# A change to a kernel

A Trainium2 kernel in Tile. Each change is traced through the code before it is run; then its result is given, and at the end why.

## The inputs

From the reference program:

~~~python
D_MODEL = 1024
BATCH = 1
SEQ = 512
DEPTH = 1
CHUNK = 64
MIX_WIDTH = D_MODEL
CONV_WIDTH = MIX_WIDTH // 2
CONV_HEADS = 8
CONV_K = 3
POOL_WIDTH = MIX_WIDTH - CONV_WIDTH
POOL_WINDOWS = (2, 4, 8, 16)
POOL_GROUPS = len(POOL_WINDOWS)
POOL_GW = POOL_WIDTH // POOL_GROUPS
IN_PROJ = 3 * CONV_WIDTH + POOL_WIDTH
N_GROUPS = 4
EXPERTS_PER_GROUP = 8
TOP_K_EXPERTS = 2
D_EXPERT = D_MODEL // 4
PLE_DIM = 256
LN_EPS = 1e-5
DEEPNORM_ALPHA = (2.0 * DEPTH) ** 0.25
DEEPNORM_BETA = (8.0 * DEPTH) ** -0.25
kernel_name = "hybrid_conv_pool_hmoe_deepnorm_block"
_drawn_inputs = setup_inputs
def setup_inputs(seed: int = 0) -> dict:
    key = jax.random.key(seed)
    ks = jax.random.split(key, 26)
    f32 = jnp.float32
    nrm = lambda k, shape, s: (jax.random.normal(k, shape, f32) * s)
    E = EXPERTS_PER_GROUP
    return {
        "x": nrm(ks[0], (BATCH, SEQ, D_MODEL), 1.0),
        "p": nrm(ks[1], (DEPTH, BATCH, SEQ, PLE_DIM), 1.0),
        "ln_in_g": 1.0 + nrm(ks[2], (D_MODEL,), 0.02),
        "ln_in_b": nrm(ks[3], (D_MODEL,), 0.02),
        "w_in": nrm(ks[4], (DEPTH, D_MODEL, IN_PROJ), D_MODEL ** -0.5),
        "conv_w": nrm(ks[5], (DEPTH, CONV_K, CONV_WIDTH), CONV_K ** -0.5),
        "conv_b": nrm(ks[6], (DEPTH, CONV_WIDTH), 0.02),
        "pool_w": nrm(ks[7], (DEPTH, POOL_GROUPS, POOL_GW, POOL_GW), POOL_GW ** -0.5),
        "pool_scale": 1.0 + nrm(ks[8], (DEPTH, POOL_WIDTH), 0.02),
        "w_out": nrm(ks[9], (DEPTH, MIX_WIDTH, D_MODEL), MIX_WIDTH ** -0.5 * DEEPNORM_BETA),
        "ln1_g": 1.0 + nrm(ks[10], (DEPTH, D_MODEL), 0.02),
        "ln1_b": nrm(ks[11], (DEPTH, D_MODEL), 0.02),
        "w_rg": nrm(ks[12], (DEPTH, D_MODEL, N_GROUPS), D_MODEL ** -0.5),
        "b_rg": nrm(ks[13], (DEPTH, N_GROUPS), 0.01),
        "w_re": nrm(ks[14], (DEPTH, N_GROUPS, D_MODEL, E), D_MODEL ** -0.5),
        "b_re": nrm(ks[15], (DEPTH, N_GROUPS, E), 0.01),
        "w_gate": nrm(ks[16], (DEPTH, N_GROUPS, E, D_MODEL, D_EXPERT), D_MODEL ** -0.5),
        "w_up": nrm(ks[17], (DEPTH, N_GROUPS, E, D_MODEL, D_EXPERT), D_MODEL ** -0.5),
        "w_down": nrm(ks[18], (DEPTH, N_GROUPS, E, D_EXPERT, D_MODEL), D_EXPERT ** -0.5 * DEEPNORM_BETA),
        "w_pg": nrm(ks[19], (DEPTH, D_MODEL, D_MODEL), D_MODEL ** -0.5),
        "b_pg": nrm(ks[20], (DEPTH, D_MODEL), 0.02),
        "w_ple": nrm(ks[21], (DEPTH, PLE_DIM, D_MODEL), PLE_DIM ** -0.5 * DEEPNORM_BETA),
        "ln2_g": 1.0 + nrm(ks[22], (DEPTH, D_MODEL), 0.02),
        "ln2_b": nrm(ks[23], (DEPTH, D_MODEL), 0.02),
    }
def setup_inputs(seed=0):
    import zlib
    import numpy as np
    out = dict(_drawn_inputs(seed))
    spreads = {}
    factors = {'conv_b': 5.587,
     'pool_scale': 6.178,
     'b_rg': 31.277,
     'b_re': 17.923,
     'b_pg': 29.514,
     'ln2_g': 8.036,
     'ln2_b': 8.24,
     'ln_in_b': 3.905}
    for name, (base, spread) in spreads.items():
        noise = np.random.default_rng([zlib.crc32(name.encode()), seed]).standard_normal(out[name].shape)
        drawn = base * np.exp(spread * noise) if base else spread * noise
        out[name] = __import__('jax').numpy.asarray(drawn.astype(out[name].dtype))
    for name, factor in factors.items():
        out[name] = (out[name] * factor).astype(out[name].dtype)
    return out
~~~

## The kernel

This version passes the check below. Parts that the changes do not touch are left out, as marked.

~~~python
import numpy as np
from contextlib import ExitStack
import concourse.bass as bass
import concourse.tile as tile
from concourse import mybir
from concourse.bass import ds
from concourse._compat import with_exitstack
F32 = mybir.dt.float32
F32R = mybir.dt.float32r
BF16 = mybir.dt.bfloat16
F16 = mybir.dt.float16
U32 = mybir.dt.uint32
I32 = mybir.dt.int32
AF = mybir.ActivationFunctionType
OP = mybir.AluOpType
AX = mybir.AxisListType
PSUM = bass.MemoryType.PSUM
DRAM = bass.MemoryType.DRAM
P = 128
T = 512
NC = T // P
D = 1024
KD = D // P
E = 32
EPG = 8
NG = 4
F = 256
CK = 3
WINDOWS = (2, 4, 8, 16)
ALPHA = 2.0 ** 0.25
EPS = 1e-5
NST = 4
SEQ = 'qhpqhpqpppp'
_Q = [tuple((18 + 4 * i + j, 32) for j in range(4)) for i in range(3)]
_H = [((4, 96), (30, 32)), ((5, 96), (31, 32))]
_P = [((6 + 2 * i, 64), (7 + 2 * i, 64)) for i in range(6)]
ORDER_S = [((0, 64), (1, 64)), ((2, 64), (3, 64))] + [{"q": _Q, "h": _H, "p": _P}[k].pop(0) for k in SEQ]
def _layout():
    slots, cap, g0 = [], {}, {}
    def slot(*lanes):
        s = len(slots)
        q, out = 0, []
        for r, w in lanes:
            cap[r], g0[r] = w, s * P + q
            while w:
                m = 64 if (w >= 64 and q % 64 == 0) else 32
                out.append((q, m, r))
                q += m
                w -= m
        slots.append(out)
    for lanes in ORDER_S:
        slot(*lanes)
    return slots, [cap[r] for r in range(E)], [g0[r] for r in range(E)]
SLOTS, CAP, G0 = _layout()
NS = len(SLOTS)
NOV = 8
# ... lines 57 to 64 left out
NPAR = _n
NPA = _c["lb"].stop
ROWS = ("ln_in_g", "ln_in_b", "ln1_g", "ln1_b", "ln2_g", "ln2_b", "b_pg")
BIG = 8192.0
# ... lines 69 to 83 left out
    key = np.array([2.0 ** 23 - 2.0 ** 16 * e if e < NST else 32 - e for e in range(E)])
# ... lines 85 to 90 left out
    rows = np.stack([f(k).reshape(-1) for k in ROWS])
# ... lines 92 to 113 left out
def block_kernel(ctx: ExitStack, tc: tile.TileContext, I, out):
    nc = tc.nc
    V, A, G, PE, SP = nc.vector, nc.scalar, nc.gpsimd, nc.tensor, nc.sync
    const = ctx.enter_context(tc.tile_pool(name="const", bufs=1))
    p1 = ctx.enter_context(tc.tile_pool(name="p1", bufs=1))
    small = ctx.enter_context(tc.tile_pool(name="small", bufs=1))
    ps = ctx.enter_context(tc.tile_pool(name="ps", bufs=1, space=PSUM))
    dram = ctx.enter_context(tc.tile_pool(name="dram", bufs=1, space=DRAM))
    ctx.enter_context(tc.manual_schedule())
    _pi = [0]
    banks = {"u": [0, 1, 2, 3], "t": [4, 5, 6, 7]}
    def pst(tag, nm="", shape=(P, 512), dt=F32):
        _pi[0] += 1
        banks[tag].append(banks[tag].pop(0))
        return ps.tile(list(shape), dt, tag=f"b{banks[tag][-1]}", name=f"{tag}{_pi[0]}_{nm}")
    def sm(nm, *shape, dt=F32, tag=None, bufs=1):
        return small.tile([P, *shape], dt, tag=tag or nm, bufs=bufs, name=nm)
    def s32(nm, *shape, dt=F32):
        return small.tile([E, *shape], dt, tag=nm, name=nm)
    def tmp(tag, bufs, shape, nm, dt=F32):
        return p1.tile(shape, dt, tag=tag, bufs=bufs, name=nm)
    par = const.tile([P, NPAR], F32, name="par")
    C = {k: par[:, v] for k, v in _c.items()}
    idn = C["ident"]
    tok = const.tile([P, NC, D], F32, name="tok")
    wrt = const.tile([P, KD, 40], F32, name="wrt")
    ob = const.tile([P, P], BF16, name="ob")
    ub = const.tile([P, P], BF16, name="ub")
    onr = const.tile([P, P], F32R, name="onr")
    onf = onr.bitcast(F32)
    eps_t = const.tile([P, 1], F32, name="eps_t")
    sgn = const.tile([P, 1], F32, name="sgn")
    h1d = dram.tile([1 + T, D], F32, name="h1d")
    SLOT = {}
    def mm3(o, lh, ll, rh, rl, start, stop):
        PE.matmul(o, lh, rh, start=start, stop=False)
        PE.matmul(o, lh, rl, start=False, stop=False)
        PE.matmul(o, ll, rh, start=False, stop=stop)
    stt_, mvt, rst, nmt = {}, {}, {}, {}
    def ln_part(key, src, h, n=2):
        if h == 0:
            stt_[key] = sm(f"st{key}", n, 6, tag=f"st{n}", bufs=4)
        V.bn_stats(stt_[key][:, h, :], src[:, h * (D // n):(h + 1) * (D // n)])
    def ln_var(key):
        mvt[key] = sm(f"mv{key}", 2, tag="mv", bufs=4)
        V.bn_aggr(mvt[key], stt_[key])
        rst[key] = sm(f"rs{key}", 1, tag="rs", bufs=4)
        A.activation(rst[key], mvt[key][:, 1:2], AF.Sqrt, bias=eps_t)
    def ln_rs(key):
        V.reciprocal(rst[key], rst[key])
    def ln_nm(key):
        nmt[key] = sm(f"nm{key}", 1, tag="nm", bufs=4)
        V.tensor_scalar(nmt[key], mvt[key][:, 0:1], rst[key], -1.0, OP.mult, OP.mult)
    raws, wsp = {}, {}
    def load_raw(n, parts=1):
        raws[n] = tmp(f"raw{n % 2}", 1, [P, 2, D], f"raw_{n}")
        if n < 8:
            src = I["win"][ORDER[n]]
        else:
            src = I["wout"][n - 8].rearrange("p (j k) n -> p j (k n)", j=2)
        for j in range(parts):
            js = slice(j * 2 // parts, (j + 1) * 2 // parts)
            SP.dma_start(raws[n][:, js, :], src[:, js, :])
    def split(n, js=(0, 1), eng=None, mid=None):
        if n not in wsp:
            if n < 10:
# ... lines 180 to 198 left out
    ORDER = [4, 2, 0, 6, 7, 5, 3, 1]
# ... lines 200 to 222 left out
    warm = sm("warm", 1)
# ... lines 224 to 233 left out
    def norm0(c):
        if c < 2:
            lo, hi = tok[:, c, 0:512], tok[:, c, 512:D]
            A.activation(lo, lo, AF.Identity, bias=nmt[c], scale=rst[c])
            G.tensor_scalar(hi, hi, rst[c], nmt[c], OP.mult, OP.add)
        else:
            G.tensor_scalar(tok[:, c, :], tok[:, c, :], rst[c], nmt[c], OP.mult, OP.add)
    def tr0(half):
        hps[half] = [pst("t", f"h{half}") for _ in range(4)]
        for c in range(2):
            for k in range(KD):
                PE.transpose(hps[half][k // 2][:, (k % 2) * 256 + c * P:(k % 2) * 256 + (c + 1) * P],
                             tok[:, 2 * half + c, k * P:(k + 1) * P], idn)
    fulls = {}
    def full0(half, kk):
        fulls[half, kk] = tmp(("cv", "ct")[kk % 2], 2, [P, 2, 256], f"full{half}{kk}")
        for i in range(2):
            src, dst = hps[half][kk][:, i * 256:(i + 1) * 256], fulls[half, kk][:, i, :]
            g, b = C["lg"][:, 2 * kk + i:2 * kk + i + 1], C["lb"][:, 2 * kk + i:2 * kk + i + 1]
            if i == 0:
                A.activation(dst, src, AF.Identity, bias=b, scale=g)
            else:
                V.tensor_scalar(dst, src, g, b, OP.mult, OP.add)
    def split0(half, kk):
        sl = slice(half * 256, half * 256 + 256)
        A.copy(hTh2[kk][:, :, sl], fulls[half, kk])
        (G if kk % 2 else V).tensor_sub(hTl2[kk][:, :, sl], fulls[half, kk], hTh2[kk][:, :, sl].bitcast(F32))
    ups = {}
    def umm(n, j, half, ks):
        if (n, j) not in ups:
            ups[n, j] = pst("u", f"u{n}{j}")
        o = ups[n, j]
        ns = slice(0, 512) if half is None else slice(half * 256, half * 256 + 256)
        h, l = wsp[n]
        for k in ks:
            kn = slice(k * P, (k + 1) * P)
            mm3(o[:, ns], h[j][:, kn], l[j][:, kn], hTh[k][:, ns], hTl[k][:, ns], k == 0, k == KD - 1)
# ... lines 271 to 322 left out
    yTl = [tmp(f"yl{i}", 1, [P, KD, 256], f"yTl{i}", F32R) for i in range(2)]
    def put_y(k, full):
        for i in range(2):
            f = full[:, i * 256:(i + 1) * 256]
            A.copy(yTh[i][:, k, :], f)
            V.tensor_sub(yTl[i][:, k, :], f, yTh[i][:, k, :].bitcast(F32))
# ... lines 329 to 346 left out
    def pool_b(g):
        o = pst("t", f"pw{g}")
        PE.matmul(o, poolw[:, g, :], pm[g], start=True, stop=True)
        fy.reverse()
        full = fy[0]
        V.tensor_scalar_mul(full, o, C["psc"][:, g:g + 1])
        put_y(4 + g, full)
# ... lines 354 to 377 left out
    def residual0():
        for j in range(2):
            A.mul(bc[:, j, :], bc[:, j, :], ALPHA)
        for c in range(NC):
            G.tensor_mul(tok[:, c, :], tok[:, c, :], bc[:, 0, :])
            G.tensor_add(tok[:, c, :], tok[:, c, :], bc[:, 1, :])
        bc1 = tmp("bc", 1, [P, 2, D], "bc1")
        for j in range(2):
            SP.dma_start(bc1[:, j, :], I["rows"][2 + j:3 + j].broadcast_to([P, D]))
        return bc1
    wrg, rbb = const.tile([P, KD, 40], F32, name="wrg"), const.tile([P, 40], F32, name="rbb")
    b1r = {}
    def router_prep(kk):
        for k in range(4 * kk, 4 * kk + 4):
            G.tensor_scalar(wrg[:, k, :], wrt[:, k, :], C["l1g"][:, k:k + 1], 0.0, OP.mult, OP.add)
        b1r[kk] = tmp("full", 2, [P, 4, 40], f"b1r{kk}")
        ks = slice(4 * kk, 4 * kk + 4)
        G.tensor_tensor(b1r[kk], wrt[:, ks, :], C["l1b"][:, ks].unsqueeze(2).broadcast_to([P, 4, 40]), OP.mult)
    def router_bias(kk):
        if kk == 0:
            b1r["p"] = pst("t", "rb")
        for k in range(4):
            PE.matmul(b1r["p"][:, 0:40], onf, b1r[kk][:, k, :], start=(kk + k == 0), stop=(kk == 1 and k == 3))
        if kk == 1:
            V.tensor_tensor(rbb, b1r["p"][:, 0:40], C["rb"], OP.add)
    ple = {}
    def ple_bias():
        raw, hi = tmp("vp", 1, [34, 512], "bpgr"), tmp("pm", 1, [34, 512], "bpgh", F32R)
        r = tmp("rw", 1, [34, 512], "bpg", F32R)
        for h in range(2):
            hs = slice(32 * h, 32 * h + 2)
            b, bh, one2 = raw[hs, :], hi[hs, :], idn[hs, 32 * h + 1:32 * h + 2]
            SP.dma_start(b, I["rows"][6:7, h * 512:(h + 1) * 512].broadcast_to([2, 512]))
            G.tensor_scalar(sgn[hs, :], one2, -2.0, 1.0, OP.mult, OP.add)
            G.tensor_copy(bh, b)
            G.tensor_scalar(b, b, one2, 0.0, OP.mult, OP.add)
            G.tensor_scalar(bh.bitcast(F32), bh.bitcast(F32), sgn[hs, :], 0.0, OP.mult, OP.add)
            G.tensor_add(r[hs, :], b, bh.bitcast(F32))
            ple["b", h] = r[hs, :]
    def ple_loads():
        ple["pT"] = [tmp(("vp", "pm")[k], 1, [P, T], f"pT{k}") for k in range(2)]
        for k in range(2):
            SP.dma_start(ple["pT"][k], I["pT"][:, k, :])
    def ple_loads2(j):
        ple["w", j] = tmp("sp", 2, [P, 2, 256], f"wple{j}")
        SP.dma_start(ple["w", j], I["wple"][j])
    pend = []
    for n in range(8):
        b = ORDER[n]
        for j in range(2):
            if n == 1:
                umm(n, j, 1, range(KD))
            elif n > 1:
                umm(n, j, None, range(KD))
            while pend and (n >= 6 or len(pend) > 1):
                pend.pop(0)()
            if j == 0 and n >= 1:
                split(n + 1, (0,))
                split(n + 1, (1,), G if n < 3 else V)
                load_raw(n + 3)
            u = ups[n, j]
            if b >= 6:
                g = 2 * (b - 6) + j
                pool_a(g, u)
                pend.append(lambda g=g: pool_b(g))
            else:
                conv_epi(b, 2 * (b % 2) + j, u)
        if n in (2, 4):
            router_prep(n // 2 - 1)
        if n == 2:
            bc1 = residual0()
        if n in (4, 6):
            router_bias(n // 2 - 2)
        if n == 5:
            ple_bias()
        if n == 7:
            ple_loads()
            ple_loads2(0)
            ple_loads2(1)
    pieces = [("pg", 0, 0)]
    for s, lanes in enumerate(SLOTS):
        rs = list(dict.fromkeys(r for _, _, r in lanes))
        for j in range(3):
            if s == NS - 1 and j in HALVES:
                pieces += [("half", r, j) for r in rs] + [("rest", r, j) for r in rs]
            else:
                pieces += [("x", r, j) for r in rs]
        if s in PG_AFTER:
            pieces.append(("pg", 1 + PG_AFTER.index(s), 0))
    free = ["ra0"]
    W = {}
    regs = {}
    clk, ready = {"pe": 0.0, "dma": -2.0}, {}
    def pump(n=99, eng=SP):
        while pieces and n and (free or pieces[0][0] == "rest"):
            n -= 1
            kind, r, j = pieces[0]
            if kind != "pg" and r >= NST and "eid" not in regs:
                return
            pieces.pop(0)
            if "eid" in regs:
                clk["dma"] = max(clk["dma"], clk["pe"] + 1.5) + (2.92 if kind in ("pg", "x") else 1.46)
            if kind == "rest":
                SP.dma_start(W["x", r, j][0][:, 1024:], I["wx"][ds(regs[r], 1), j, :, 1024:].rearrange("o p n -> p (o n)"))
                ready["x", r, j] = clk["dma"] + 2.0
                continue
            tag = free.pop(0)
            w = tmp(tag, 1, [P, 2048], f"w_{kind}{r}_{j}")
            if kind == "pg":
                eng.dma_start(w, I["wpg"][r])
            elif r < NST:
                eng.dma_start(w, I["wx"][r, j])
            else:
                if r not in regs:
                    regs[r] = SP.value_load(regs["eid"][r:r + 1, 0:1], min_val=0, max_val=E - 1)
                n_ = 2048 if kind == "x" else 1024
                SP.dma_start(w[:, 0:n_], I["wx"][ds(regs[r], 1), j, :, 0:n_].rearrange("o p n -> p (o n)"))
            key = (kind if kind == "pg" else "x", r, j)
            W[key] = (w, tag)
            ready[key] = clk["dma"] + 2.0
    bc2, ytags = [], []
    def done(*keys):
        for k in keys:
            tag = W.pop(k)[1]
            if tag == "bc" and len(pieces) < 16:
                bc2.append(tmp("bc", 1, [P, 2, D], "bc2"))
            elif k[0] == "x" and not ytags:
                ytags.append(tag)
            else:
                free.append(tag)
        pump()
    lrow = {}
    def last_load():
        for i, tag in enumerate(("vp", "pm", "sp", "sp")):
            lrow[i] = tmp(tag, 2 if tag == "sp" else 1, [1, 512], f"row2{i}")
            SP.dma_start(lrow[i], I["rows"][4 + i // 2:5 + i // 2, (i % 2) * 512:(i % 2) * 512 + 512])
    def last_rows():
        if not bc2:
            bc2.append(tmp("bc", 1, [P, 2, D], "bc2"))
        for i in range(4):
            G.partition_broadcast(bc2[0][:, i // 2, (i % 2) * 512:(i % 2) * 512 + 512], lrow[i])
    h1T = tmp("h1T", 1, [P, KD, T], "h1T")
    korder = [0, 1, 4, 5, 6, 7, 2, 3]
    def wout(c, j, mid=None):
        o = pst("u", f"o{c}{j}")
        h, l = wsp[8 + j]
        i, cs = c // 2, slice((c % 2) * P, (c % 2 + 1) * P)
        for n, k in enumerate(korder):
            if mid and n == 2:
                mid()
            kn = slice((k % 4) * 256, (k % 4 + 1) * 256)
            mm3(o[:, 0:256], yTh[i][:, k, cs], yTl[i][:, k, cs], h[k // 4][:, kn], l[k // 4][:, kn], n == 0, n == KD - 1)
        js = slice(j * 256, (j + 1) * 256)
        def add():
            V.tensor_add(tok[:, c, js], tok[:, c, js], o[:, 0:256])
            ln_part(f"1{c}", tok[:, c, :], j, 4)
        return add
    def ln1(c):
        key = f"1{c}"
        ln_var(key)
        ln_rs(key)
        for h in range(2):
            hs = slice(h * 512, (h + 1) * 512)
            V.tensor_scalar(tok[:, c, hs], tok[:, c, hs], mvt[key][:, 0:1], rst[key], OP.subtract, OP.mult)
    xnT = {}
    def tr1(c):
        for kk in range(2):
            pt = pst("t", f"tr{c}{kk}")
            for k in range(4):
                PE.transpose(pt[:, k * P:(k + 1) * P], tok[:, c, (4 * kk + k) * P:(4 * kk + k + 1) * P], idn)
            xnT[c, kk] = fy[kk].rearrange("p (k t) -> p k t", t=P)
            (A.copy if kk == 0 else V.tensor_copy)(xnT[c, kk], pt.rearrange("p (k t) -> p k t", t=P))
    def h1t(c):
        for k in range(KD):
            A.activation(h1T[:, k, c * P:(c + 1) * P], xnT[c, k // 4][:, k % 4, :], AF.Identity,
                         bias=C["l1b"][:, k:k + 1], scale=C["l1g"][:, k:k + 1])
    def affine1(c, eng=G):
        G.tensor_mul(tok[:, c, :], tok[:, c, :], bc1[:, 0, :])
        G.tensor_add(tok[:, c, :], tok[:, c, :], bc1[:, 1, :])
        eng.dma_start(h1d[1 + c * P:1 + (c + 1) * P, :], tok[:, c, :])
    def scale1(c):
        G.tensor_scalar(tok[:, c, :], tok[:, c, :], ALPHA, 0.0, OP.mult, OP.add)
    L = sm("L", NC, 40)
# ... lines 561 to 564 left out
    def router(c):
        rps[c] = pst("t", f"lg{c}")
        for k in range(KD):
            PE.matmul(rps[c][:, 0:40], xnT[c, k // 4][:, k % 4, :], wrg[:, k, :], start=(k == 0), stop=(k == KD - 1))
# ... lines 569 to 571 left out
        og, sel, es, oe = sm("og", NG), sm("sel", NG, EPG), sm("es", EPG), sm("oe", 2, EPG)
# ... lines 573 to 589 left out
        st = {}
        def emb(k):
            if k == 0:
                st["z"] = pst("u" if j == 0 and c >= 2 else "q", f"pg{j}{c}")
                if c % 2 == 0:
                    sgp[j] = tmp("ct", 2, [P, 2, 256], f"sgp{j}{c}")
                st["s"] = sgp[j][:, c % 2, :]
            PE.matmul(st["z"][:, 256:512], ple["pT"][k][:, cs], ple["w", j][:, k, :], start=(k == 0), stop=(k == 1))
# ... lines 598 to 605 left out
            def add():
                V.tensor_mul(st["s"], st["z"][:, 256:512], st["s"])
                G.tensor_add(tok[:, c, js], tok[:, c, js], st["s"])
# ... lines 609 to 619 left out
    def there():
        if not quanta:
            return False
        j = quanta[0][0]
        return j == 0 or (("pg", j, 0) in W and max(ready["pg", j, 0], ready.get(("w", j), 0)) < clk["pe"])
    def fill(n):
        while n > 0 and quanta and (n > 500 or there()):
            quanta.pop(0)[1]()
            clk["pe"] += 0.43
            n -= 1
    def fill_until(*keys):
        t, n = max(ready[k] for k in keys), 0
        while there() and clk["pe"] + 0.43 * LEAN < t and n < MAXF:
            fill(1)
            n += 1
        clk["pe"] = max(clk["pe"], t)
# ... lines 636 to 644 left out
    G.tensor_copy(ub, C["utri"])
# ... lines 646 to 660 left out
        add = wout(c, 3, (lambda: router(2)) if c == 3 else None)
# ... lines 662 to 722 left out
    def bcE(a):
        return a.unsqueeze(1).broadcast_to([P, NC, E])
# ... lines 725 to 728 left out
    def lists(gp, iotas, ns, nm, oq):
        V.tensor_tensor(gq.rearrange("p (i c) e -> p i c e", i=2), A12,
                        gp.unsqueeze(1).broadcast_to([P, 2, NC, E]), OP.mult)
        gi, si = sm("gi", 2 * NC, 1, dt=I32), sm("si", 2 * NC, 1, dt=I32)
        with nc.allow_low_precision(reason="whole numbers"):
            V.tensor_reduce(gi, gq, AX.X, OP.add)
        V.tensor_scalar(si, gi, 7, None, OP.arith_shift_right)
        V.tensor_scalar(gi, gi, 127, None, OP.bitwise_and)
        oq = oq.rearrange("p (a q) -> p a q", q=P)
        V.tensor_tensor(oq, C["iota"][:, 0:P].unsqueeze(1).broadcast_to([P, 2 * NC, P]),
                        gi.broadcast_to([P, 2 * NC, P]), OP.is_equal)
        osl = sm("osl", 2 * NC, ns, dt=F16, tag="osl")
        V.tensor_tensor(osl, iotas.unsqueeze(1).broadcast_to([P, 2 * NC, ns]),
                        si.broadcast_to([P, 2 * NC, ns]), OP.is_equal)
        r = sm("r0", 2, NC, ns, dt=F16)
        V.tensor_tensor(r, osl.rearrange("p (i c) s -> p i c s", i=2),
                        C["tok1"].unsqueeze(1).unsqueeze(3).broadcast_to([P, 2, NC, ns]), OP.mult)
        tp = pst("t", f"tab{nm}")
        for a in range(2 * NC):
            PE.matmul(tp[:, 0:ns], oq[:, a, :], r[:, a // NC, a % NC, :], start=(a == 0), stop=(a == 2 * NC - 1))
        idx, tkf = sm("idx" + nm, ns, dt=I32), sm("tkf" + nm, ns)
        V.tensor_copy(idx, tp[:, 0:ns])
        V.tensor_scalar(tkf, tp[:, 0:ns], -1.0, None, OP.add)
        return oq, osl, idx, tkf
    def slot_weights(oq, osl, ns, nm, ob_):
        tp = pst("t", f"wt{nm}")
        ob_ = ob_.rearrange("p (a q) -> p a q", q=P)
        V.tensor_copy(ob_, oq)
        for j in range(3):
            r3 = sm(f"r3{j}", 2 * NC, ns, dt=BF16, tag=f"r{(j + 1) % 3}")
            V.tensor_tensor(r3, osl, wparts[j].rearrange("p i c -> p (i c)").unsqueeze(2).broadcast_to(
                [P, 2 * NC, ns]), OP.mult)
            for a in range(2 * NC):
                PE.matmul(tp[:, 0:ns], ob_[:, a, :], r3[:, a, :], start=(j == 0 and a == 0),
                          stop=(j == 2 and a == 2 * NC - 1))
        wsl = sm("wsl" + nm, ns)
        V.tensor_copy(wsl, tp[:, 0:ns])
        return wsl
    xgs, xTs, gps, ohs, acts, aTs, ys = {}, {}, {}, {}, {}, {}, {}
    def gather(s, idx, i, dst=None):
        xgs[s] = tmp(f"x{s % 2}", 1, [P, D], f"xg{s}") if dst is None else dst
        clk["dma"] += 1.46
        G.indirect_dma_start(out=xgs[s], out_offset=None, in_=h1d,
                             in_offset=bass.IndirectOffsetOnAxis(ap=idx[:, i:i + 1], axis=0),
                             bounds_check=T, oob_is_err=False)
    def xtr(s, dst=None):
        xTs[s] = tmp("x2", 1, [P, KD, P], f"xT{s}") if dst is None else dst
        for kk in range(2):
            pt = pst("t", f"xt{s}{kk}")
            for k in range(4):
                PE.transpose(pt[:, k * P:(k + 1) * P], xgs[s][:, (4 * kk + k) * P:(4 * kk + k + 1) * P], idn)
            A.copy(xTs[s][:, 4 * kk:4 * kk + 4, :], pt.rearrange("p (k t) -> p k t", t=P))
    def gate_up(s, lanes, kh, mid=None):
        if kh == 0:
            gps[s] = pst("g" if s < NS else "q", f"gu{s}")
        g = gps[s]
        for k in range(4 * kh, 4 * kh + 4):
            if mid and k % 4 == 2:
                mid()
            for q, m, r in lanes:
                PE.matmul(g[q:q + m, :], xTs[s][:, k, q:q + m],
                          W["x", r, kh][0][:, (k % 4) * 512:(k % 4 + 1) * 512],
                          start=(k == 0), stop=(k == KD - 1), tile_position=(0, q))
        clk["pe"] += 3.45
        done(*[("x", r, kh) for r in dict.fromkeys(r for _, _, r in lanes)])
    def act(s, wsl, tkf, i, oh=None):
        g = gps[s]
        sa = tmp("ct", 2, [P, 2, F], f"sa{s}")
        A.activation(sa[:, 0, :], g[:, 0:F], AF.Sigmoid)
        V.tensor_mul(sa[:, 0, :], g[:, 0:F], sa[:, 0, :])
        V.scalar_tensor_tensor(sa[:, 1, :], g[:, F:2 * F], wsl[:, i:i + 1], sa[:, 0, :], OP.mult, OP.mult)
        acts[s] = sa
        ohs[s] = tmp("cv", 2, [P, T], f"oh{s}", F32R) if oh is None else oh
        V.tensor_scalar(ohs[s], C["iota"], tkf[:, i:i + 1], None, OP.is_equal)
    def atr(s):
        pt = pst("t", f"at{s}")
        for c in range(2):
            PE.transpose(pt[:, c * P:(c + 1) * P], acts[s][:, 1, c * P:(c + 1) * P], idn)
        aTs[s] = tmp("full", 2, [P, 2, P], f"aT{s}")
        A.copy(aTs[s], pt[:, 0:2 * P].rearrange("p (c t) -> p c t", t=P))
    def down(s, lanes, y2=None):
        if y2 is None:
            y2 = tmp(ytags[0] if s < NS - 1 else tl[2], 1, [P, 2, D], f"y{s}", F32R)
        yh, yl = y2[:, 0, :], y2[:, 1, :]
        if s == NS - 1:
            yp = [pst("t", f"y{s}{h}") for h in range(2)]
            order = [(0, 0), (0, 1), (1, 0), (1, 1)]
        else:
            yp = [pst("u", f"y{s}{h}") for h in range(2)]
            order = [(0, 0), (1, 0), (0, 1), (1, 1)]
        for c, h in order:
            hs = slice(h * 512, (h + 1) * 512)
            for q, m, r in lanes:
                PE.matmul(yp[h][q:q + m, :], aTs[s][:, c, q:q + m],
                          W["x", r, 2][0][:, c * D + h * 512:c * D + (h + 1) * 512],
                          start=(c == 0), stop=(c == 1), tile_position=(0, q))
            if c == 0:
                continue
            if s == NS - 1 and h == 1:
                add_rows(s, ZO[0], (0,))
                residual(ZO[2])
            A.copy(yh[:, hs], yp[h])
            V.tensor_sub(yl[:, hs], yp[h], yh[:, hs].bitcast(F32))
            ys[s] = (yh, yl)
        clk["pe"] += 3.6
        done(*[("x", r, 2) for r in dict.fromkeys(r for _, _, r in lanes)])
    def scatter(s, cs=range(NC), mid=None):
        yh, yl = ys[s]
        for c in cs:
            for h in range(2):
                if mid and h:
                    mid()
                hs = slice(h * 512, (h + 1) * 512)
                o = pst("u", f"sc{s}{c}{h}")
                PE.matmul(o, ohs[s][:, c * P:(c + 1) * P], yh[:, hs], start=True, stop=False)
                PE.matmul(o, ohs[s][:, c * P:(c + 1) * P], yl[:, hs], start=False, stop=True)
                V.tensor_add(tok[:, c, hs], tok[:, c, hs], o)
            clk["pe"] += 0.88
    eid = s32("eid", 1, dt=I32)
    G.tensor_copy(eid, ef)
    A.copy(warm[0:E, :], ef)
    pump(99, A)
    regs["eid"] = eid
    pump(PUMPS[2])
    oq, osl, idx, tkf = lists(gp, C["iota"][:, 0:NS], NS, "m", oqm)
    gather(0, idx, 0)
    gather(1, idx, 1)
    pump()
    scale1(2)
    scale1(3)
    gx, wt, dd, dn = sm("gx", NC, NG), sm("wt", 2, NC), sm("dd", NC, 1), sm("dn", NC, 1)
    gsum = sm("gsum", NC, 1)
    V.tensor_tensor(gx, L[:, :, 0:NG], mg[:, :, 0:1].broadcast_to([P, NC, NG]), OP.subtract)
    V.tensor_tensor(dd, me[:, :, 1:2], me[:, :, 0:1], OP.subtract)
    A.activation(gx, gx, AF.Exp)
    A.activation(dd, dd, AF.Exp)
    V.tensor_reduce(gsum, gx, AX.X, OP.add)
    V.reciprocal(gsum, gsum)
    V.tensor_scalar(dn, dd, 1.0, None, OP.add)
# ... lines 868 to 870 left out
    V.tensor_tensor(wt[:, 1, :].unsqueeze(2), dd, dn, OP.mult)
    wparts = [sm(f"wp{j}", 2, NC, dt=BF16) for j in range(3)]
    for j in range(3):
        V.tensor_copy(wparts[j], wt)
        if j < 2:
            V.tensor_tensor(wt, wt, wparts[j], OP.subtract)
    fill(FILL[5])
    xtr(0)
    wsl = slot_weights(oq, osl, NS, "m", oqb)
    for add in hold[1:]:
        add()
    hold.clear()
    free.append("mx")
    pump()
    gate_up(0, SLOTS[0], 0)
    fill(len(quanta) - 3 * 10 * NC)
    gate_up(0, SLOTS[0], 1)
    ov, ui, u = s32("ov", 1), s32("ui", 1, dt=I32), s32("u", 1, dt=BF16)
    nov_t = small.tile([1, 1], I32, tag="nov", name="nov")
    def units():
        capp, capb = pst("t", "cap"), s32("capb", 1, dt=BF16)
        V.tensor_copy(capb, C["capcol"][0:E, :])
        PE.matmul(capp[0:E, 0:1], roT, capb, start=True, stop=True)
        V.tensor_tensor(ov, cnt, capp[0:E, 0:1], OP.subtract)
        V.tensor_scalar(ui, ov, 0.0, 31.0, OP.max, OP.add)
        V.tensor_scalar(ui, ui, 5, None, OP.arith_shift_right)
        V.tensor_copy(u, ui)
    def units_sum():
        nvp = pst("t", "nov")
        PE.matmul(nvp[0:1, 0:1], u, ob[0:E, 0:1], start=True, stop=True)
        V.tensor_copy(nov_t, nvp[0:1, 0:1])
    def overflow():
        nov = nc.values_load(nov_t[0:1, 0:1], min_val=0, max_val=E)
        with tc.If(nov > 0):
            ocp, orp, eop = pst("t", "offc"), pst("t", "offr"), pst("u", "eov")
            scr = tmp("h1T", 1, [P, 2048], "scr")
            oho = tmp("rw", 1, [P, T], "oho", F32R)
            y2o = tmp(free.pop(0), 1, [P, 2, D], "y2o", F32R)
            fa, fb = scr[:, 0:512], scr[0:E, 512:640].bitcast(BF16)
            base, go = fa[:, 0:E], fa[:, P:P + NC * E].rearrange("p (c e) -> p c e", e=E)
            ur, om, om2 = fb[:, 0:P], fb[:, P:P + E], fb[:, P + E:P + 2 * E]
            off, offe, ec = s32("off", 1), s32("offe", 1), s32("ec", 1, dt=BF16)
            PE.matmul(ocp[0:E, 0:1], ub[0:E, 0:E], u, start=True, stop=True)
            V.tensor_copy(off, ocp[0:E, 0:1])
            V.tensor_tensor(offe, off, u, OP.add)
            V.tensor_scalar(om, C["iota"][0:E, 0:E], off, None, OP.is_ge)
            V.tensor_scalar(om2, C["iota"][0:E, 0:E], offe, None, OP.is_lt)
            V.tensor_tensor(om, om, om2, OP.mult)
            V.tensor_copy(ec, C["ecol"][0:E, :])
            PE.matmul(eop[0:E, 0:1], om, ec, start=True, stop=True)
            eov = s32("eov", 1, dt=I32)
            V.tensor_copy(eov, eop[0:E, 0:1])
            V.tensor_copy(ur, u.broadcast_to([E, P]))
            PE.matmul(orp[:, 0:E], ur, ub[0:E, 0:E], start=True, stop=True)
            V.scalar_tensor_tensor(base, orp[:, 0:E], 32.0, ends, OP.mult, OP.subtract)
            V.tensor_scalar(go, gp, BIG, 2.0 * BIG, OP.is_lt, OP.mult)
            V.tensor_tensor(go, go, gp, OP.add)
            V.tensor_tensor(go, go, bcE(base), OP.add)
            V.tensor_scalar(go, go, -BIG, None, OP.add)
            oqo, oslo, idxo, tkfo = lists(go, C["iota"][:, 0:NOV], NOV, "o", scr[:, 1024:1536].bitcast(F16))
            wslo = slot_weights(oqo, oslo, NOV, "o", scr[:, 1536:2048].bitcast(BF16))
            def quad(j):
                s = NS + j
                lanes = [(32 * l, 32, ("v", j, l)) for l in range(4)]
                ev = [SP.value_load(eov[4 * j + l:4 * j + l + 1, 0:1], min_val=0, max_val=E - 1) for l in range(4)]
                def load(i):
                    for l in range(4):
                        tag = free.pop(0)
                        w = tmp(tag, 1, [P, 2048], f"w_v{j}{l}_{i}")
                        SP.dma_start(w, I["wx"][ds(ev[l], 1), i].rearrange("o p n -> p (o n)"))
                        W["x", ("v", j, l), i] = (w, tag)
                gather(s, idxo, j, tmp(f"x{(NS - 2) % 2}", 1, [P, D], f"xg{s}"))
                xtr(s, scr[:, 0:D].rearrange("p (k t) -> p k t", t=P))
                for kh in range(2):
                    load(kh)
                    gate_up(s, lanes, kh)
                act(s, wslo, tkfo, j, oho)
                atr(s)
                load(2)
                down(s, lanes, y2o)
                scatter(s)
                if j + 1 < NOV:
                    with tc.If(nov > 4 * (j + 1)):
                        quad(j + 1)
            quad(0)
    zs, tsp = {}, {}
    def split_tok(c, eng):
        hs, ls = tsp["h"][:, c, :], tsp["l", c // 2][:, c % 2, :]
        A.copy(hs, tok[:, c, :])
        eng.tensor_sub(ls, tok[:, c, :], hs.bitcast(F32))
        tsp[c] = (hs, ls)
    def zadd(c, h, lhs, rows, last=False):
        first = (c, h) not in zs
        if first:
            zs[c, h] = pst("z", f"z{c}{h}")
        for i in range(2):
            PE.matmul(zs[c, h], lhs, rows[i][:, h * 512:(h + 1) * 512], start=first and i == 0, stop=last and i == 1)
    def residual(c, hs=(0, 1)):
        for h in hs:
            zadd(c, h, tsp["id"], tsp[c])
    def add_rows(s, c, hs=(0, 1)):
        for h in hs:
            zadd(c, h, ohs[s][:, c * P:(c + 1) * P], ys[s], s == NS - 1)
    def end_mid():
        add_rows(NS - 2, ZO[0])
        add_rows(NS - 2, ZO[1])
    clk["pe"] = 8.0
    for s in range(NS):
        lanes = SLOTS[s]
        rs = list(dict.fromkeys(r for _, _, r in lanes))
        end = s == NS - 1
        if end:
            fill(999)
            last_load()
            tl = [free.pop(0) for _ in range(3)]
            overflow()
            banks["z"] = [6, 7, 3, 1, 2, 0]
            tsp["id"] = tmp("full", 2, [P, P], "idr", F32R)
            A.copy(tsp["id"], idn)
            tsp["h"] = tmp("h1T", 1, [P, NC, D], "tokh", F32R)
            for i in range(2):
                tsp["l", i] = tmp(tl[i], 1, [P, 2, D], f"tokl{i}", F32R)
            for i, eng in enumerate((V, G, G, V)):
                split_tok(ZO[i], eng)
            last_rows()
        if s:
            fill_until(*[("x", r, 0) for r in rs])
            gate_up(s, lanes, 0)
            if not end:
                scatter(s - 1, (0, 1))
            else:
                residual(ZO[0])
            fill_until(*[("x", r, 1) for r in rs])
            gate_up(s, lanes, 1, end_mid if end else None)
        act(s, wsl, tkf, s)
        if s + 2 < NS:
            gather(s + 2, idx, s + 2)
        if end:
            residual(ZO[1])
            add_rows(s - 1, ZO[2], (0,))
            atr(s)
            add_rows(s - 1, ZO[2], (1,))
        else:
            xtr(s + 1)
            if s:
                scatter(s - 1, (2,))
            else:
                fill(FILL0)
            atr(s)
            clk["pe"] += 1.2
            if s:
                scatter(s - 1, (3,), lambda: fill(MIDF))
        fill(FILLS[s])
        if s == 1:
            units()
        if s == 2:
            units_sum()
        fill_until(*[("x", r, 2) for r in rs])
        down(s, lanes)
    bc2 = bc2[0]
    def last_stats(c, h):
        key = f"2{c}"
        if h == 0:
            stt_[key] = sm(f"st{key}", 2, 6, tag="st2", bufs=4)
        V.bn_stats(stt_[key][:, h, :], zs[c, h])
    def last_norm(c):
        for h in range(2):
            lo, hi = h * 512, min(h * 512 + 512, POOL[c])
            if lo < hi:
                if h == 0:
                    ln_nm(f"2{c}")
                t = tok[:, c, lo:hi]
                A.activation(t, zs[c, h][:, 0:hi - lo], AF.Identity, bias=nmt[f"2{c}"], scale=rst[f"2{c}"])
                G.tensor_mul(t, t, bc2[:, 0, lo:hi])
        if POOL[c]:
            t = tok[:, c, 0:POOL[c]]
            G.tensor_add(t, t, bc2[:, 1, 0:POOL[c]])
    def affine_a(c):
        for h in range(2):
            lo, hi = max(h * 512, POOL[c]), h * 512 + 512
            if lo < hi:
                V.scalar_tensor_tensor(tok[:, c, lo:hi], zs[c, h][:, lo - h * 512:], mvt[f"2{c}"][:, 0:1],
                                       bc2[:, 0, lo:hi], OP.subtract, OP.mult)
    def affine_b(c):
        if POOL[c] < D:
            if not POOL[c]:
                ln_rs(f"2{c}")
            for lo, hi in ((POOL[c], D),) if c != ZO[3] else ((0, 640), (640, D)):
                t = tok[:, c, lo:hi]
                V.scalar_tensor_tensor(t, t, rst[f"2{c}"], bc2[:, 1, lo:hi], OP.mult, OP.add)
    s = NS - 1
    add_rows(s, ZO[0], (1,))
    add_rows(s, ZO[1])
    add_rows(s, ZO[2])
    banks["z"] = list(banks["t"])
    for h in range(2):
        residual(ZO[3], (h,))
        add_rows(s - 1, ZO[3], (h,))
        add_rows(s, ZO[3], (h,))
    late = []
    for c in ZO:
        last_stats(c, 0)
        for f in late:
            f()
        last_stats(c, 1)
        ln_var(f"2{c}")
        late = [lambda c=c: ln_rs(f"2{c}"), lambda c=c: last_norm(c)] if POOL[c] else []
    last = [c for c in ZO if POOL[c] < D]
    for i, c in enumerate(last):
        affine_a(c)
        if i == 0:
            for f in late:
                f()
        if i:
            affine_b(last[i - 1])
    affine_b(last[-1])
    for c, lo, hi in STORES:
        SP.dma_start(out[c * P:(c + 1) * P, lo:hi], tok[:, c, lo:hi])
MIDF = 4
WLAG = 2.0
HALVES = (0, 1, 2)
PG_AFTER = (2, 4, 6)
WARM = 56
PUMPS = (4, 2, 1)
FILL = (7, 4, 7, 0, 10, 12)
FILL0 = 4
FILLS = [2] * 13
LEAN = 1.0
MAXF = 10
ZO = (2, 0, 3, 1)
POOL = (0, 0, 1024, 640)
STORES = ((2, 0, D), (0, 0, D), (3, 0, 640), (3, 640, D), (1, 0, 640), (1, 640, D))
def kernel(**inputs):
    import concourse.bacc as _bacc
    from concourse.bass_utils import run_bass_kernel_spmd as _run
    nc = _bacc.Bacc("TRN2", target_bir_lowering=False, num_devices=1)
    arrays = {k + "_in": np.ascontiguousarray(v) for k, v in _host(inputs).items()}
    I = {k[:-3]: nc.dram_tensor(k, v.shape, mybir.dt.from_np(v.dtype), kind="ExternalInput").ap()
         for k, v in arrays.items()}
    out = nc.dram_tensor("out_dram", (T, D), F32, kind="ExternalOutput").ap()
    with tile.TileContext(nc) as tc:
        block_kernel(tc, I, out)
    r = _run(nc, [arrays], core_ids=[0])
    return r.results[0]["out_dram"].reshape(1, T, D)
~~~

## The check

Each version is built for the chip and then run in the instruction-level simulator with its race detector on. The run must end, and the outputs must be finite and agree with the reference within bounds. A version can fail by a data race, a semaphore race, a deadlock, NaN or inf, wrong values, a read of memory that it has not written, or a refusal by the build. The simulator fills memory that was never written with NaN and refuses most reads of bytes that still belong to an earlier tile. Tile gives a tile its slot at its first write; tiles of one tag take their slots in the order in which the code first writes them, while other ready work may be reordered; a deadlock over slots is found when the kernel is built.

## Change 1, to the kernel above

~~~diff
--- before.py
+++ after.py
@@ -465,11 +465,12 @@
         if s in PG_AFTER:
             pieces.append(("pg", 1 + PG_AFTER.index(s), 0))
     free = ["ra0"]
+    keep = [0]
     W = {}
     regs = {}
     clk, ready = {"pe": 0.0, "dma": -2.0}, {}
     def pump(n=99, eng=SP):
-        while pieces and n and (free or pieces[0][0] == "rest"):
+        while pieces and n and (len(free) > keep[0] or pieces[0][0] == "rest"):
             n -= 1
             kind, r, j = pieces[0]
             if kind != "pg" and r >= NST and "eid" not in regs:
@@ -795,9 +796,13 @@
         g = gps[s]
         sa = tmp("ct", 2, [P, 2, F], f"sa{s}")
         A.activation(sa[:, 0, :], g[:, 0:F], AF.Sigmoid)
+        if s == NS - 1:
+            A.activation(warm, eps_t, AF.Sqrt)
         V.tensor_mul(sa[:, 0, :], g[:, 0:F], sa[:, 0, :])
         V.scalar_tensor_tensor(sa[:, 1, :], g[:, F:2 * F], wsl[:, i:i + 1], sa[:, 0, :], OP.mult, OP.mult)
         acts[s] = sa
+        if s == NS - 1:
+            return
         ohs[s] = tmp("cv", 2, [P, T], f"oh{s}", F32R) if oh is None else oh
         V.tensor_scalar(ohs[s], C["iota"], tkf[:, i:i + 1], None, OP.is_equal)
     def atr(s):
@@ -807,16 +812,13 @@
         aTs[s] = tmp("full", 2, [P, 2, P], f"aT{s}")
         A.copy(aTs[s], pt[:, 0:2 * P].rearrange("p (c t) -> p c t", t=P))
     def down(s, lanes, y2=None):
-        if y2 is None:
-            y2 = tmp(ytags[0] if s < NS - 1 else tl[2], 1, [P, 2, D], f"y{s}", F32R)
-        yh, yl = y2[:, 0, :], y2[:, 1, :]
         if s == NS - 1:
-            yp = [pst("t", f"y{s}{h}") for h in range(2)]
-            order = [(0, 0), (0, 1), (1, 0), (1, 1)]
+            y2 = ys[s] = tmp(tl[2], 1, [P, 2, 512], f"y{s}")
         else:
-            yp = [pst("u", f"y{s}{h}") for h in range(2)]
-            order = [(0, 0), (1, 0), (0, 1), (1, 1)]
-        for c, h in order:
+            y2 = tmp(ytags[0], 1, [P, 2, D], f"y{s}", F32R) if y2 is None else y2
+            yh, yl = y2[:, 0, :], y2[:, 1, :]
+        yp = [pst("u", f"y{s}{h}") for h in range(2)]
+        for c, h in ((0, 0), (0, 1), (1, 0), (1, 1)) if s == NS - 1 else ((0, 0), (1, 0), (0, 1), (1, 1)):
             hs = slice(h * 512, (h + 1) * 512)
             for q, m, r in lanes:
                 PE.matmul(yp[h][q:q + m, :], aTs[s][:, c, q:q + m],
@@ -824,9 +826,9 @@
                           start=(c == 0), stop=(c == 1), tile_position=(0, q))
             if c == 0:
                 continue
-            if s == NS - 1 and h == 1:
-                add_rows(s, ZO[0], (0,))
-                residual(ZO[2])
+            if s == NS - 1:
+                (V.tensor_copy if h else A.copy)(y2[:, h, :], yp[h])
+                continue
             A.copy(yh[:, hs], yp[h])
             V.tensor_sub(yl[:, hs], yp[h], yh[:, hs].bitcast(F32))
             ys[s] = (yh, yl)
@@ -953,63 +955,81 @@
                     with tc.If(nov > 4 * (j + 1)):
                         quad(j + 1)
             quad(0)
-    zs, tsp = {}, {}
+    tsp, sel, zr = {}, {}, []
     def split_tok(c, eng):
         hs, ls = tsp["h"][:, c, :], tsp["l", c // 2][:, c % 2, :]
         A.copy(hs, tok[:, c, :])
         eng.tensor_sub(ls, tok[:, c, :], hs.bitcast(F32))
         tsp[c] = (hs, ls)
-    def zadd(c, h, lhs, rows, last=False):
-        first = (c, h) not in zs
-        if first:
-            zs[c, h] = pst("z", f"z{c}{h}")
-        for i in range(2):
-            PE.matmul(zs[c, h], lhs, rows[i][:, h * 512:(h + 1) * 512], start=first and i == 0, stop=last and i == 1)
-    def residual(c, hs=(0, 1)):
-        for h in hs:
-            zadd(c, h, tsp["id"], tsp[c])
-    def add_rows(s, c, hs=(0, 1)):
-        for h in hs:
-            zadd(c, h, ohs[s][:, c * P:(c + 1) * P], ys[s], s == NS - 1)
-    def end_mid():
-        add_rows(NS - 2, ZO[0])
-        add_rows(NS - 2, ZO[1])
+    def selectors():
+        s = NS - 1
+        tc_ = tmp("ct", 2, [P, P], "tkc")
+        V.tensor_copy(tc_, tkf[:, s:s + 1].broadcast_to([P, P]))
+        pt = pst("t", "tkr")[:, 0:P]
+        PE.transpose(pt, tc_, idn)
+        sr, sf = tmp("x1", 1, [P, NC + 1, P], "sel", F32R), tmp("rw", 1, [P, P], "self")
+        V.tensor_scalar(sf, pt, tkf[:, s:s + 1], None, OP.is_equal)
+        for c in range(NC):
+            V.tensor_scalar(sr[:, c, :], pt, 1.0, C["tok1"][:, c:c + 1], OP.add, OP.is_equal)
+        V.tensor_scalar(sr[:, NC, :], pt, tkf[:, s - 1:s], None, OP.is_equal)
+        sel.update({c: sr[:, c, :] for c in range(NC)}, prev=sr[:, NC, :], own=sf)
+        drop, neg, to = sm("drop", 1), sm("neg", 1), sm("to", 1, dt=I32)
+        tu = tmp("ct", 2, [P, P], "tu")
+        V.tensor_tensor(tu, sf, C["utri"], OP.mult)
+        V.tensor_reduce(drop, tu, AX.X, OP.add)
+        V.tensor_scalar(neg, tkf[:, s:s + 1], 0.0, None, OP.is_lt)
+        V.tensor_tensor(drop, drop, neg, OP.add)
+        V.tensor_scalar(drop, drop, 1.0, BIG, OP.min, OP.mult)
+        V.tensor_tensor(to, drop, tkf[:, s:s + 1], OP.add)
+        sel["to"] = to
+    def take_rows(c):
+        for h in range(2):
+            for i in range(2):
+                PE.matmul(zr[h], sel[c], tsp[c][i][:, h * 512:(h + 1) * 512], start=(c == 0 and i == 0), stop=False)
+    def take_prev():
+        for h in range(2):
+            for i in range(2):
+                PE.matmul(zr[h], sel["prev"], ys[NS - 2][i][:, h * 512:(h + 1) * 512], start=False, stop=False)
+    def take_own(h):
+        PE.matmul(zr[h], sel["own"], ys[NS - 1][:, h, :], start=False, stop=True)
     clk["pe"] = 8.0
     for s in range(NS):
         lanes = SLOTS[s]
         rs = list(dict.fromkeys(r for _, _, r in lanes))
         end = s == NS - 1
-        if end:
+        if s == NS - 4:
+            keep[0] = 8
+        if s == NS - 2:
             fill(999)
-            last_load()
             tl = [free.pop(0) for _ in range(3)]
             overflow()
-            banks["z"] = [6, 7, 3, 1, 2, 0]
-            tsp["id"] = tmp("full", 2, [P, P], "idr", F32R)
-            A.copy(tsp["id"], idn)
-            tsp["h"] = tmp("h1T", 1, [P, NC, D], "tokh", F32R)
-            for i in range(2):
-                tsp["l", i] = tmp(tl[i], 1, [P, 2, D], f"tokl{i}", F32R)
-            for i, eng in enumerate((V, G, G, V)):
-                split_tok(ZO[i], eng)
+            keep[0] = 0
+            pump()
+            last_load()
             last_rows()
+            selectors()
+        if end:
+            zr += [pst("q", f"zr{h}") for h in range(2)]
         if s:
             fill_until(*[("x", r, 0) for r in rs])
             gate_up(s, lanes, 0)
             if not end:
                 scatter(s - 1, (0, 1))
             else:
-                residual(ZO[0])
+                for c in range(NC):
+                    take_rows(c)
+                scatter(s - 1, (0,))
             fill_until(*[("x", r, 1) for r in rs])
-            gate_up(s, lanes, 1, end_mid if end else None)
+            gate_up(s, lanes, 1, (lambda: scatter(NS - 2, (1,))) if end else None)
+        if end:
+            scatter(s - 1, (2,))
         act(s, wsl, tkf, s)
         if s + 2 < NS:
             gather(s + 2, idx, s + 2)
         if end:
-            residual(ZO[1])
-            add_rows(s - 1, ZO[2], (0,))
+            scatter(s - 1, (3,))
             atr(s)
-            add_rows(s - 1, ZO[2], (1,))
+            take_prev()
         else:
             xtr(s + 1)
             if s:
@@ -1020,6 +1040,12 @@
             clk["pe"] += 1.2
             if s:
                 scatter(s - 1, (3,), lambda: fill(MIDF))
+        if s == NS - 2:
+            tsp["h"] = tmp("h1T", 1, [P, NC, D], "tokh", F32R)
+            for i in range(2):
+                tsp["l", i] = tmp(tl[i], 1, [P, 2, D], f"tokl{i}", F32R)
+            for c, eng in enumerate((G, V, G, V)):
+                split_tok(c, eng)
         fill(FILLS[s])
         if s == 1:
             units()
@@ -1027,65 +1053,36 @@
             units_sum()
         fill_until(*[("x", r, 2) for r in rs])
         down(s, lanes)
+    for h in range(2):
+        take_own(h)
     bc2 = bc2[0]
-    def last_stats(c, h):
+    def stats(key, src):
+        for h in range(2):
+            ln_part(key, src, h) if not isinstance(src, list) else None
+    def affine(key, dst, src, lo, hi):
+        V.scalar_tensor_tensor(dst, src, mvt[key][:, 0:1], bc2[:, 0, lo:hi], OP.subtract, OP.mult)
+    for c in range(NC):
         key = f"2{c}"
-        if h == 0:
-            stt_[key] = sm(f"st{key}", 2, 6, tag="st2", bufs=4)
-        V.bn_stats(stt_[key][:, h, :], zs[c, h])
-    def last_norm(c):
         for h in range(2):
-            lo, hi = h * 512, min(h * 512 + 512, POOL[c])
-            if lo < hi:
-                if h == 0:
-                    ln_nm(f"2{c}")
-                t = tok[:, c, lo:hi]
-                A.activation(t, zs[c, h][:, 0:hi - lo], AF.Identity, bias=nmt[f"2{c}"], scale=rst[f"2{c}"])
-                G.tensor_mul(t, t, bc2[:, 0, lo:hi])
-        if POOL[c]:
-            t = tok[:, c, 0:POOL[c]]
-            G.tensor_add(t, t, bc2[:, 1, 0:POOL[c]])
-    def affine_a(c):
-        for h in range(2):
-            lo, hi = max(h * 512, POOL[c]), h * 512 + 512
-            if lo < hi:
-                V.scalar_tensor_tensor(tok[:, c, lo:hi], zs[c, h][:, lo - h * 512:], mvt[f"2{c}"][:, 0:1],
-                                       bc2[:, 0, lo:hi], OP.subtract, OP.mult)
-    def affine_b(c):
-        if POOL[c] < D:
-            if not POOL[c]:
-                ln_rs(f"2{c}")
-            for lo, hi in ((POOL[c], D),) if c != ZO[3] else ((0, 640), (640, D)):
-                t = tok[:, c, lo:hi]
-                V.scalar_tensor_tensor(t, t, rst[f"2{c}"], bc2[:, 1, lo:hi], OP.mult, OP.add)
-    s = NS - 1
-    add_rows(s, ZO[0], (1,))
-    add_rows(s, ZO[1])
-    add_rows(s, ZO[2])
-    banks["z"] = list(banks["t"])
+            ln_part(key, tok[:, c, :], h)
+        ln_var(key)
+        V.scalar_tensor_tensor(tok[:, c, :], tok[:, c, :], mvt[key][:, 0:1], bc2[:, 0, :], OP.subtract, OP.mult)
+        ln_rs(key)
+        V.scalar_tensor_tensor(tok[:, c, :], tok[:, c, :], rst[key], bc2[:, 1, :], OP.mult, OP.add)
+        SP.dma_start(out[c * P:(c + 1) * P, :], tok[:, c, :])
+    key = "2r"
+    stt_[key] = sm("st2r", 2, 6)
     for h in range(2):
-        residual(ZO[3], (h,))
-        add_rows(s - 1, ZO[3], (h,))
-        add_rows(s, ZO[3], (h,))
-    late = []
-    for c in ZO:
-        last_stats(c, 0)
-        for f in late:
-            f()
-        last_stats(c, 1)
-        ln_var(f"2{c}")
-        late = [lambda c=c: ln_rs(f"2{c}"), lambda c=c: last_norm(c)] if POOL[c] else []
-    last = [c for c in ZO if POOL[c] < D]
-    for i, c in enumerate(last):
-        affine_a(c)
-        if i == 0:
-            for f in late:
-                f()
-        if i:
-            affine_b(last[i - 1])
-    affine_b(last[-1])
-    for c, lo, hi in STORES:
-        SP.dma_start(out[c * P:(c + 1) * P, lo:hi], tok[:, c, lo:hi])
+        V.bn_stats(stt_[key][:, h, :], zr[h])
+    ln_var(key)
+    row = tmp("x0", 1, [P, D], "row")
+    for h in range(2):
+        t = row[:, h * 512:(h + 1) * 512]
+        V.scalar_tensor_tensor(t, zr[h], mvt[key][:, 0:1], bc2[:, 0, h * 512:(h + 1) * 512], OP.subtract, OP.mult)
+    ln_rs(key)
+    V.scalar_tensor_tensor(row, row, rst[key], bc2[:, 1, :], OP.mult, OP.add)
+    G.indirect_dma_start(out=out, out_offset=bass.IndirectOffsetOnAxis(ap=sel["to"][:, 0:1], axis=0),
+                         in_=row, in_offset=None, bounds_check=T - 1, oob_is_err=False)
 MIDF = 4
 WLAG = 2.0
 HALVES = (0, 1, 2)
@@ -1098,8 +1095,9 @@
 LEAN = 1.0
 MAXF = 10
 ZO = (2, 0, 3, 1)
-POOL = (0, 0, 1024, 640)
-STORES = ((2, 0, D), (0, 0, D), (3, 0, 640), (3, 640, D), (1, 0, 640), (1, 640, D))
+POOL = (0, 640, 1024, 0)
+VP = {0: ((0, D),), 3: ((0, 512), (512, D)), 1: ((640, D),)}
+STORES = ((0, 0, D), (2, 0, D), (3, 0, 512), (3, 512, D), (1, 640, D), (1, 0, 640))
 def kernel(**inputs):
     import concourse.bacc as _bacc
     from concourse.bass_utils import run_bass_kernel_spmd as _run
~~~

### Trace

Step 1. Hunks in order.
- - `keep = [0]`; `pump` takes a tag only while `len(free) > keep[0]`.
- `act`: Sqrt into `warm` and an early return for s = NS-1, so there is no `ohs[12]`.
- `down`: for slot 12, `yp` moves from "t" to "u" and `y2` becomes plain F32 [P,2,512] in `tl[2]`.
- `zadd`, `residual`, `add_rows` and `end_mid` go. `selectors` (tags ct, x1, rw, small drop/neg/to), `take_rows`, `take_prev` and `take_own` arrive.
- Main loop: `keep` is 8 from s = 9; `overflow`, `last_load`, `last_rows` and `selectors` move to s = 11; `zr` takes two "q" banks; `scatter(11)` now runs for every chunk; `split_tok` closes s = 11.
- Tail: plain LN2 of `tok`, SP stores of all of `out`, then LN2 of the 128 slot-12 rows and an indirect write into `out`.
- Constants `POOL`, `VP`, `STORES`: no printed reader is left.

Step 2. Numbers. SEQ has 11 letters, so NS = 13. Slots 9 to 12 are "p": two 64-wide lanes, six weight tiles each. Slot 12 has HALVES 0,1,2, so 12 piece entries (6 half, 6 rest).

Step 3. Does `keep` starve the weights or `overflow`? `overflow` needs 3 (`tl`) + 1 (`y2o`) + 4 (`load`) = 8 tags, all by `free.pop(0)`. The old code needed the same 8 at s = 12 with six tiles held by slot 12, so the ring there has at least 14 tags. With 14: at s = 9, slots 9 and 10 are loaded plus two pieces of slot 11. Slot 9 frees 6. Slot 10's first release makes 8, its second makes 10 and two load, its third makes 10 and two load. At s = 11, slot 11 is fully loaded and exactly 8 are free. Slots 9 and 10 together return 12 tags, and `pump` never draws below 8, so the count of 8 holds for larger rings too.

Step 4. Could `pump` inside `tc.If` load slot-12 weights that only run on overflow? After `tl`, at most 5 are free, below `keep[0] = 8`. Only a leading "rest" bypasses the guard, and one `pump` call follows each run of halves with its rests as far as tags allow. Halves come first (`[("half", r, j) for r in rs] + [("rest", ...)]`), so a "rest" stays in front only if a pump stops between halves and rests, and the loop condition lets rests through. Nothing loads there; `keep[0] = 0` and `pump()` come after it.

Step 5. Tag "bc": `done` turns it into `bc2` when `len(pieces) < 16`, else returns it to `free`. If it sat in `free` at s = 11 it could land in `tl` or be lost inside `overflow`. Pieces left after three of slot 11 are 15. If "bc" was withdrawn in the old code, the ring had 15 tags to leave 14, and a window of 15 from slot 9 with no "pg" tile in the ring already reaches 15 remaining pieces, so a release of "bc" after that withdraws it. If slot 11 itself holds it, `last_rows` makes the G broadcast wait for that slot's matmuls. G's `split_tok` work then waits too, but down(11) needs only PE, A and V, so no cycle forms. The lines that fill `free` are partly left out, so a small doubt stays.

Step 6. Slots of the reused tags. "x1": xg11 was consumed by `xtr(11)` at s = 10 and overflow's `xg` is written before `sel`; 5·128·4 = 2560 bytes fits 4096. "rw": `bpg` ends with `fill(999)`, `oho` precedes `self`. "h1T": `scr` precedes `tokh`. "x0": xg12 is read by `xtr(12)` at s = 11, `row` comes last. "ct" rotates over two slots whose older tiles are consumed. `vp`, `pm`, `sp` finish with the quanta. No later tile is written ahead of an earlier reader in any of these.

Step 7. PSUM. `zr` needs two distinct "q" banks, open across s = 12. The list is set in lines left out. The old `banks["z"]` began 6, 7 while slot 12's gate was open, and used 3, 1, 2, 0 next, which agrees with a two-bank "q". `down(12)` needs two "u" banks, as down(s) did for the other slots. Each `zr[h]` has start only at c = 0, i = 0 and stop at `take_own`. The Trainium skill's PSUM page says that a first_mm clears a whole bank over its quadrants; each half has a bank of its own, so neither clears the other.

Step 8. Is the arithmetic of the rows right? `pt[p,q] = tkf[q]`. `sr[:, c, :]` is 1 where token+1 equals `tok1`, so the contraction over p picks row tkf[q] from chunk c. `prev` matches slot 11's tokens. `own` is symmetric and sums both lanes of one token. `tok` at the split holds slots 0 to 10 (`scatter(10, (3,))` precedes it), the overflow and every quantum; slots 11 and 12 are added by the selectors. Nothing is counted twice: `scatter(11)` writes `tok` after the split reads it.

Step 9. Duplicates and empties. `ub`, from `utri`, gives the exclusive offsets `off`, with `offe = off + u`; it is strictly upper. So `drop` counts later equals, and only the last of a pair keeps its address. Empty lanes have tkf = -1, so `neg` makes `drop` 8192 and `to` 8191, above `bounds_check=T - 1`, skipped. The DMA page requires unique indices in one scatter; this meets it.

Step 10. Operand legality. Transposes and fp32 matmuls have the forms used elsewhere; `take_own` pairs F32 with F32 and the rest F32R with F32R. Every V instruction on `zr`, `pt` or `yp` has one PSUM tensor input. `yp` is written on all 128 partitions by lanes at 0 and 64. `sel` in the router is a local of its own function, so it does not rebind the new `sel`. G never touches PSUM.

Step 11. Is `out` ordered? `SP.dma_start(out[...])` writes every row and `G.indirect_dma_start(out=out, ...)` rewrites some. The DMA page says DMAs are not ordered across engines without a completion wait, so a semaphore must come from the dependency tracking. `h1d` is a pool tile; `out` is a plain DRAM access pattern. Both writes name the same tensor handle and the indirect one names its whole extent, but no printed line shows whether overlaps on it are tracked. If they are not, this is a write-write race on DRAM.

Step 12. Tail order. For each chunk: stats, var, centre and gain, reciprocal, bias, store. `bc2` is full from s = 11. The row path is the same over `zr`. All values are finite: empty lanes have zero weights and a finite variance plus eps.

Step 13. Weighing. No certain fault follows from the printed lines. The riskiest new access is the indirect write over rows that SP stored; what would close it is dependency tracking on `out`, which both instructions name. Next come the "bc" tag and the hidden "q" list. The forecast is a pass, with a data race on `out` as the first alternative.

Verdict before the run: it passes the check (chance of passing: 60 in 100).

### Result

The version passed the check.

## Why change 1 passed

A near version deadlocked:

~~~text
DeadlockException: Deadlock detected!
Tile oh11_5274 (needed by I-5275, InstTensorScalarPtr from kernel.py::805) is waiting for a slot of tag 'cv' of pool 'p1' (bufs=2); all of that tag's slots are held by oh10_3618, self_5215.
Tile u360_sc1031_5306 (needed by I-5307, InstMatmult from kernel.py::843) is waiting for a slot of tag 'b1' of pool 'ps' (bufs=1); all of that tag's slots are held by u356_sc1020_5289.
If the tiles on a line above must be live at the same time, raise bufs= for their tag or give some of them another tag.
  line 1107, in kernel: with tile.TileContext(nc) as tc:
~~~

From that version to this one:

~~~diff
--- before.py
+++ after.py
@@ -802,4 +802,6 @@
         V.scalar_tensor_tensor(sa[:, 1, :], g[:, F:2 * F], wsl[:, i:i + 1], sa[:, 0, :], OP.mult, OP.mult)
         acts[s] = sa
+        if s == NS - 1:
+            return
         ohs[s] = tmp("cv", 2, [P, T], f"oh{s}", F32R) if oh is None else oh
         V.tensor_scalar(ohs[s], C["iota"], tkf[:, i:i + 1], None, OP.is_equal)
@@ -966,5 +968,5 @@
         pt = pst("t", "tkr")[:, 0:P]
         PE.transpose(pt, tc_, idn)
-        sr, sf = tmp("x1", 1, [P, NC + 1, P], "sel", F32R), tmp("cv", 2, [P, P], "self")
+        sr, sf = tmp("x1", 1, [P, NC + 1, P], "sel", F32R), tmp("rw", 1, [P, P], "self")
         V.tensor_scalar(sf, pt, tkf[:, s:s + 1], None, OP.is_equal)
         for c in range(NC):
~~~

The easiest place to break was the slot of `self`, which lives from `selectors()` at s = 11 to `take_own` after the loop. The printed version writes `tmp("rw", 1, [P, P], "self")`. Tag "rw" is idle there: `bpg` has its last readers no later than `fill(999)`, `oho` is written earlier in `overflow()`, and nothing asks for "rw" later.

The near version put `self` in "cv", which has two slots. `self` took the one oh9 had left, so oh11 had to take the one of `oh10_3618`. The message prints that pair of holders. In `act(11)` the V write of oh11 precedes `scatter(10, (2,))` and `scatter(10, (3,))`, the last readers of oh10. The V add that empties `u356_sc1020_5289` is issued after that write, and `u360_sc1031_5306` needs the same bank, b1. So V waits for oh10, oh10 waits for PE, PE waits for b1, and b1 waits for V. That V keeps its written order under `manual_schedule()` is inferred from the cycle itself.

With `self` in "rw", oh11 takes oh9's slot, free since s = 10. The rule, that a long-lived tile takes one slot from a rotation, comes from the code and the message. The early return in `act` drops only oh12, which the message does not name.

The trace in hindsight. The forecast was right. Step 6 decided it: "`bpg` ends with `fill(999)`, `oho` precedes `self`" is the reason "rw" is safe. The trace never followed the "cv" rotation of oh9, oh10 and oh11 past the new `selectors` call, which is where the near version failed. Steps 5 and 7 rested on left-out lines (some of the lines that fill `free`, and the "q" list), and step 9 read the contents of `utri` from its use. The pass settles, for the build and the race detector, step 11's open doubt about the two writes to `out`, and the doubts about "bc" and "q". It settles nothing about the chip.

To carry over. When a new tile that lives across several loop trips is given a rotating tag, check whether the next trip's tile then needs a slot whose last reader is issued behind that tile's own write.
